# A change to a kernel

A Trainium2 kernel in raw Bass. Each change is traced through the code before it is run; then its result is given, and at the end why.

## The inputs

From the reference program:

~~~python
D_MODEL = 1024
BATCH = 1
SEQ = 512
DEPTH = 1
MEM_LEN = 256
CONV_WIDTH = D_MODEL // 2
CONV_K = 3
ATT_HEADS = 8
HEAD_DIM = 64
ATT_WIDTH = ATT_HEADS * HEAD_DIM
KV_GROUPS = 2
Q_PER_KV = ATT_HEADS // KV_GROUPS
KV_WIDTH = KV_GROUPS * HEAD_DIM
MIX_WIDTH = CONV_WIDTH + ATT_WIDTH
CMP_BLOCK = 32
CMP_STRIDE = 16
CMP_HIDDEN = 256
SLC_BLOCK = 64
N_SELECT = 16
WINDOW = 512
Q_BLOCK = 128
ROPE_THETA = 10000.0
X_HEADS = 4
X_HEAD_DIM = D_MODEL // X_HEADS
D_FF = -(-8 * D_MODEL // (3 * 256)) * 256
EPS = 1e-6
FORCE = 1e4
W_IN_COLS = 3 * CONV_WIDTH + ATT_WIDTH + 6 * KV_WIDTH + 3 * ATT_HEADS
DEPTH_2 = 2
N_HEADS = 16
N_KV_HEADS = 2
GROUP = N_HEADS // N_KV_HEADS
ROT_DIM = HEAD_DIM // 4
ROPE_THETA_2 = 500000.0
WINDOW_2 = 128
BLOCK = 128
CONV_CH = D_MODEL // 2
CONV_WIDTH_2 = 31
D_FF_2 = -(-(8 * D_MODEL) // (3 * 256)) * 256
Q_W = N_HEADS * HEAD_DIM
KV_W = N_KV_HEADS * HEAD_DIM
IN_W = Q_W + 2 * KV_W + 2 * CONV_CH + 2 * D_MODEL
_drawn_inputs = setup_inputs
def setup_inputs(seed=0):
    out = dict(first_inputs(seed))
    for name, value in second_inputs(seed + 1).items():
        if name != "x":
            out[name + "_2"] = value
    return out
def setup_inputs(seed=0):
    import zlib
    import numpy as np
    out = dict(_drawn_inputs(seed))
    spreads = {}
    factors = {'pe_kc': 4.572,
     'norm_mix_2': 8.0,
     'q_norm_2': 8.0,
     'k_norm_2': 8.0,
     'sinks_2': 8.0,
     'conv_b_2': 5.647,
     'conv_ln_g_2': 8.0,
     'conv_ln_b_2': 8.0,
     'norm_ffn_2': 4.779}
    for name, (base, spread) in spreads.items():
        noise = np.random.default_rng([zlib.crc32(name.encode()), seed]).standard_normal(out[name].shape)
        drawn = base * np.exp(spread * noise) if base else spread * noise
        out[name] = __import__('jax').numpy.asarray(drawn.astype(out[name].dtype))
    for name, factor in factors.items():
        out[name] = (out[name] * factor).astype(out[name].dtype)
    return out
~~~

## The kernel

This version passes the check below. Parts that the changes do not touch are left out, as marked.

~~~python
from contextlib import ExitStack
import concourse.bass as bass
from concourse import mybir
import numpy as np
F32 = mybir.dt.float32
F32R = mybir.dt.float32r
BF16 = mybir.dt.bfloat16
I32 = mybir.dt.int32
ALU = mybir.AluOpType
ACT = mybir.ActivationFunctionType
AX = mybir.AxisListType.X
P = 128
T = 512
D = 1024
DT = D // P
# ... lines 16 to 21 left out
LAYERS = 2
# ... lines 23 to 33 left out
UNITS = U_L + LAYERS * V_N
# ... lines 35 to 41 left out
LAYER_COLS = [("norm_mix", 8), ("norm_ffn", 8), ("q_norm", 1), ("k_norm", 1), ("sinks", 16),
# ... lines 43 to 49 left out
PACK_W = LAYER_BASE + LAYERS * LAYER_W + DT
# ... lines 51 to 64 left out
def build(nc, w, x, mem, pos, pack, tables, cmask, w2, wg, rope2, out):
    ctx = ExitStack()
    with ctx:
        def sem(name):
            return ctx.enter_context(nc.semaphore(name))
# ... lines 70 to 86 left out
        neg_sink = place("neg_sink", [P, LAYERS, 16])
# ... lines 88 to 93 left out
        h = place("h", [P, DT, T])
        act_at = [where[0]]
        y_ffn = place("y_ffn", [P, DT, T], F32, act_at)
        x_hi = place("x_hi", [P, DT, T], F32R)
        x_lo = place("x_lo", [P, DT, T], F32R)
# ... lines 99 to 145 left out
        memT = place("memT", [P, DT, MEM], F32, a)
        m_hi = place("m_hi", [P, DT, MEM], F32R, a)
        m_lo = place("m_lo", [P, DT, MEM], F32R, a)
        kx = place("kx", [P, DT, MEM], F32, a)
        vx = place("vx", [P, 2, D], F32, a)
        qx = place("qx", [P, DT, T], F32, a)
        yb = place("yb", [P, DT, T], F32, a)
# ... lines 153 to 168 left out
        sga = place("sga", [P, DT, T], F32, a)
        sgb = place("sgb", [P, DT, T], F32, a)
        o_hi = nc.alloc_sbuf_tensor_at("o_hi", [P, DT, T], F32R, offset=sg_at)
        o_lo = nc.alloc_sbuf_tensor_at("o_lo", [P, DT, T], F32R, offset=sg_at + DT * T * 4)
# ... lines 173 to 183 left out
        bank = ctx.enter_context(nc.psum_tensor("bank", [P, 8, T], F32))
# ... lines 185 to 192 left out
        raw_in = [sem(f"raw_in{s}") for s in range(SLOTS)]
        hi_ready, lo_ready, unit_done = sem("hi_ready"), sem("lo_ready"), sem("unit_done")
        x_in = [sem(f"x_in{k}") for k in range(5)]
        first_in, second_in, ident_in = sem("first_in"), sem("second_in"), sem("ident_in")
        first_gains_in, first_hi, first_lo = sem("first_gains_in"), sem("first_hi"), sem("first_lo")
        gains_in, out_done = sem("gains_in"), sem("out_done")
        const_ready, mask_ready = sem("const_ready"), sem("mask_ready")
        sq_ready, acc_ready, stat_done, std_ready, inv_ready, row_done, r_ready = (sem(n) for n in (
            "sq_ready", "acc_ready", "stat_done", "std_ready", "inv_ready", "row_done", "r_ready"))
        mem_hi, mem_lo = sem("mem_hi"), sem("mem_lo")
        pre_hi, pre_lo, h_ready, t_ready, y_ready = (sem(n) for n in (
            "pre_hi", "pre_lo", "h_ready", "t_ready", "y_ready"))
        NORM_MIX, NORM_MEM, NORM_MIXP, NORM_X, NORM_XP, NORM_F, NORM_FP, NORM_L = range(8)
        half_done = sem("half_done")
# ... lines 207 to 214 left out
        Y_BEFORE, H_BEFORE, H_LAYERS = (0, 8, 18), (0, 8, 24), 40
# ... lines 216 to 238 left out
        def sum_result_squares(pool, n):
            for k in range(1, 6):
                pool.wait_ge(sq_ready, squares_before(n) + k + 1)
                pool.wait_ge(acc_ready if k > 1 else stat_done, n * 7 + k - 1 if k > 1 else nth(n))
                pool.tensor_tensor(acc[:, :], sq[:, 0, :] if k == 1 else acc[:, :], sq[:, k % 2, :],
                                   ALU.add).then_inc(acc_ready, 3 if k == 5 else 1)
        def sum_squares(pool, n, width=T):
            for k in range(1, 8):
# ... lines 247 to 251 left out
                pool.tensor_tensor(acc[:, 0:width], sq[:, 0, 0:width] if k == 1 else acc[:, 0:width], sq[:, k % 2, 0:width],
                                   ALU.add).then_inc(acc_ready, 1)
# ... lines 254 to 312 left out
        def pre_norm_lo(dve, i, k, gain, layer=None):
            dve.wait_ge(pre_hi, pre_before(i) + k + 1)
            dve.scalar_tensor_tensor(out=x_lo[:, k, :], in0=h[:, k, :], scalar=col(gain, k, layer),
                                     in1=x_hi[:, k, :], op0=ALU.mult, op1=ALU.subtract).then_inc(pre_lo, 1)
# ... lines 317 to 369 left out
        def third_unit(pe, u, norm, before=0):
# ... lines 371 to 379 left out
        def linear_halves(pe, us, pre, q, n, norm):
# ... lines 381 to 383 left out
            for half in range(2):
                for k in range(8):
                    pe.wait_ge(pre_lo, pre_before(pre) + 8 * half + k + 1)
# ... lines 387 to 390 left out
                            mm.then_inc(unit_done, 1)
                    if half == 0 and k == 0:
                        half_columns(pe, n, 1)
                    if half == 0 and k == 2:
                        half_rows(pe, n, 1)
            pe.wait_ge(y_ready, Y_BEFORE[q] + 10)
            third_unit(pe, us[2], norm, 4)
        def tokens_major(pe, u, hi, lo, blocks, c0, n, bank_of):
            wh, wl = ki(w_hi, u.slot), ki(w_lo, u.slot)
            for b_ in blocks:
                bk, at = bank_of(b_)
                dst = bank[:, bk, at:at + n]
                for k in range(8):
                    xh, xl = hi[:, k, b_ * P:(b_ + 1) * P], lo[:, k, b_ * P:(b_ + 1) * P]
                    pe.matmul(dst, xh, wh[:, k, c0:c0 + n], start=(k == 0), stop=False)
                    pe.matmul(dst, xl, wh[:, k, c0:c0 + n], start=False, stop=False)
                    mm = pe.matmul(dst, xh, wl[:, k, c0:c0 + n], start=False, stop=(k == 7))
            return mm
        def units(eng, first, count, layer, body):
            turns = count // SLOTS
            if turns >= 2:
                with eng.Fori(0, turns) as i:
                    for s in range(SLOTS):
                        body(Unit(first + s, layer, i), s, i)
            else:
# ... lines 416 to 421 stand in the diff
            return j if i is None else i * SLOTS + j
        def pick(t, j, i):
            return t[:, j, :] if i is None else t[:, bass.ds(i * SLOTS + j, 1), :].rearrange("p o t -> p (o t)")
        def ffn_up_act(act, first, call, layer, ahead=False):
            def body(u, j, i):
                n = tile_of(j, i) + call * FT
                g, up = bank[:, 2 * u.slot, :], bank[:, 2 * u.slot + 1, :]
                if not ahead:
                    split_hi(act, Unit(u.n0 + SLOTS, layer, i))
                act.wait_ge(gu_scaled, n * 2 + 1)
                act.activation(silu[:, :], g, ACT.Silu).then_inc(silu_done, 1)
                act.wait_ge(f_ready, n + 1)
                act.activation(pick(f_hi, j, i), up, ACT.Copy).then_inc(f_hi_done, 1)
                if ahead and j < FT - 1:
                    split_hi(act, Unit(u.n0 + SLOTS + 1, layer, i))
            units(act, first, FT, layer, body)
        def ffn_up_dve(dve, first, norm, call, layer, ahead=False):
            def body(u, j, i):
                n = tile_of(j, i) + call * FT
                g, up = bank[:, 2 * u.slot, :], bank[:, 2 * u.slot + 1, :]
                dve.wait_ge(unit_done, u.n + 1)
                dve.wait_ge(r_ready, nth(norm) + 1)
                dve.tensor_tensor(g, g, rbc[:, :], ALU.mult).then_inc(gu_scaled, 1)
                dve.tensor_tensor(up, up, rbc[:, :], ALU.mult).then_inc(gu_scaled, 1)
                if not ahead:
# ... lines 447 to 453 left out
                    split_lo(dve, Unit(u.n0 + SLOTS + 1, layer, i))
            units(dve, first, FT, layer, body)
        def ffn_pe(pe, first, pre, norm, call, layer):
            us = [Unit(first + s, layer) for s in range(3)]
            if layer is None:
                linear_halves(pe, us, pre, 1, NORM_XP, norm)
            else:
                linear_joined(pe, us, lambda k: pe.wait_ge(pre_lo, pre_before(pre) + k + 1), norm)
            def body(u, j, i):
                pe.wait_ge(f_lo_done, tile_of(j, i) + call * FT + 1)
                linear(pe, u)
            units(pe, first + 3, FT - 3, layer, body)
            down = first + FT
            if layer is None:
                down_halves(pe, down)
                return
            with pe.Fori(0, 2) as i:
                for g in range(2):
                    for part in range(3):
                        u = Unit(down + g * 3 + part, layer)
                        n = i * 6 + u.n
                        if g == 0:
                            pe.wait_ge(f_lo_done, call * FT + (FT if part == 2 else FT - 2))
                        pe.wait_ge(lo_ready, n + 1)
                        ks = range(8 * part, min(8 * part + 8, FT))
# ... lines 479 to 484 stand in the diff
                for part in range(3):
                    u = Unit(down + g * 3 + part)
                    if g == 0:
                        pe.wait_ge(f_lo_done, FT if part == 2 else FT - 2)
                    if (g, part) == (3, 0):
                        pe.wait_ge(y_ready, Y_BEFORE[2] + 4)
                    pe.wait_ge(lo_ready, u.n + 1)
                    ks = range(8 * part, min(8 * part + 8, FT))
                    if g < 3:
                        for m in range(2):
                            for k in ks:
                                mm = products(pe, u, m, k - 8 * part, k, g % 2, k == 0, k == FT - 1, f_hi, f_lo)
                        mm.then_inc(unit_done, 1)
                        continue
                    for half in range(2):
                        for m in range(2):
                            for k in ks:
                                mm = products(pe, u, m, k - 8 * part, k, g, k == 0, k == FT - 1, f_hi, f_lo, HT,
                                              to=2 + 2 * half + m, at=half * HT)
                                if half and part == 2 and (m, k) == (0, 18):
                                    half_columns(pe, NORM_FP, 0)
                            if half and m:
                                mm.then_inc(unit_done, 1)
                            elif part == 2:
                                mm.then_inc(half_done, 1)
                            if half and part == 2 and m == 0:
                                half_rows(pe, NORM_FP, 0)
        block = ctx.enter_context(nc.Block())
        @block.sync
        def _(sp):
            sp.dma_start(w_raw[:, 0, 0:QUARTER], w[0, :, 0:QUARTER]).then_inc(first_in, 16)
            sp.dma_start(w_raw[:, 0, QUARTER:HALF], w[0, :, QUARTER:HALF]).then_inc(second_in, 16)
            sp.dma_start(w_raw[:, 0, HALF:], w[0, :, HALF:]).then_inc(raw_in[0], 16)
            sp.dma_start(gains[:, FIRST_GAINS:], pack[:, FIRST_GAINS:]).then_inc(gains_in, 16)
            sp.dma_start(ident[:, :], tables[:, 0:P]).then_inc(ident_in, 16)
            sp.dma_start(perm[:, :], tables[:, P:2 * P]).then_inc(ident_in, 16)
            sp.dma_start(w_raw[:, 1, :], w[1]).then_inc(raw_in[1], 16)
            sp.wait_ge(first_in, 16)
            sp.dma_start(pos_i[:, :], pos.to_broadcast([P, T])).then_inc(first_in, 16)
            sp.wait_ge(ident_in, 32)
            sp.dma_start(stage[:, 0:6 * P], cmask).then_inc(ident_in, 16)
            sp.dma_start(w_raw[:, 2, :], w[2]).then_inc(raw_in[2], 16)
            sp.dma_start(w2_s[:, :, :, :].rearrange("p a m d -> p (a m d)"), w2).then_inc(ident_in, 16)
            sp.dma_start(wg_s[:, :], wg).then_inc(ident_in, 16)
            with sp.Fori(1, UNITS // SLOTS) as i:
                for s in range(SLOTS):
                    sp.wait_ge(lo_ready, i * SLOTS + (s - 2))
                    sp.dma_start(w_raw[:, s, :], w[bass.ds(i * SLOTS + s, 1)].rearrange("o p c -> (o p) c"))\
                      .then_inc(raw_in[s], 16)
# ... lines 534 to 543 stand in the diff
            "square_r_ready", "fill_half", "fill_out", "hi_half", "lo_half"))
        setup_step, sin_ready = sem("setup_step"), sem("sin_ready")
        GATE_SPLIT, SINKS_NEGATED = 9, 10
        rot_done, rope_cos, rope_sin, rope_done, kx_ready = (sem(n) for n in (
            "rot_done", "rope_cos", "rope_sin", "rope_done", "kx_ready"))
        xf_ready, xc_hi_ready, xc_lo_ready, xf_pe, hid_ready, hid_turned, hc_ready = (sem(n) for n in (
            "xf_ready", "xc_hi_ready", "xc_lo_ready", "xf_pe", "hid_ready", "hid_turned", "hc_ready"))
        kc_step, vc_done, kc_rope, kcm_ready, kcm_dup, vblk_ready = (
            sem(n) for n in ("kc_step", "vc_done", "kc_rope", "kcm_ready", "kcm_dup", "vblk_ready"))
        conv_step, csq_ready, cstat_done, cstd_ready, cinv_ready, crow_done, cn_ready, mix_hi, mix_lo = (sem(n) for n in (
            "conv_step", "csq_ready", "cstat_done", "cstd_ready", "cinv_ready", "crow_done", "cn_ready", "mix_hi", "mix_lo"))
        c_sub, c_sum, c_w = sem("cmp_sub"), sem("cmp_sum"), sem("cmp_weight")
        j_s, j_max, j_neg, j_exp, j_rec, j_w, j_t, j_pta, j_ptd, j_pv, j_o = (sem("job_" + n) for n in (
            "scores", "max", "neg", "exp", "recip", "weight", "turned", "turned_copied_act",
            "turned_copied_dve", "pv", "out"))
        ao_sq, ao_std, ao_inv, ao_n, ao_t = (sem("attn_norm_" + n) for n in ("squares", "std", "inv", "scaled", "turned"))
        JOBS = QB * 8
        root_step, ROOT_STEPS = sem("root_step"), 3
        csq_added = sem("conv_squares_added")
        root_cols = [jcol[:, c:c + QB] for c in (10, 26, 42)]
        def inverse_root(pool):
            x_, y_, t_ = root_cols
            for n in range(ROOT_STEPS):
                pool.wait_ge(root_step, 4 * n + 3)
                pool.tensor_tensor(t_, y_, y_, ALU.mult).then_inc(root_step, 1)
                pool.wait_ge(root_step, 4 * n + 4)
                pool.tensor_tensor(t_, t_, x_, ALU.mult).then_inc(root_step, 1)
                pool.wait_ge(root_step, 4 * n + 5)
                pool.tensor_scalar(t_, t_, -0.5, 1.5, ALU.mult, ALU.add).then_inc(root_step, 1)
# ... lines 573 to 610 left out
        def rope_dve(dve, r):
# ... lines 612 to 617 left out
            dve.tensor_tensor(rope_tile(r), ctmp[:, r % 2, :], rot, ALU.add).then_inc(rope_done, 1)
# ... lines 619 to 642 left out
        def mixer1_pe(pe):
# ... lines 644 to 706 left out
            def compress_unit(kv, part):
                u = Unit((6, 9)[kv] + part)
                pe.wait_ge(lo_ready, u.n + 1)
                for k in range(8):
                    c, dst = 8 * part + k, bank[0:WINDOWS, 2 * kv, 0:2 * P]
# ... lines 712 to 893 left out
        def mixer1_act(act):
# ... lines 895 to 1070 left out
            for k in range(MEM_EARLY, DT):
# ... lines 1072 to 1077 left out
        def mixer1_dve(dve):
            dve.wait_ge(first_hi, 1)
            dve.tensor_tensor(quarter_of(w_lo, 0), quarter_of(w_raw, 0), quarter_of(w_hi, 0), ALU.subtract).then_inc(first_lo, 1)
            pre_norm_lo(dve, 0, 0, "mix_pre")
            dve.wait_ge(hi_half, 1)
            dve.tensor_tensor(quarter_of(w_lo, 1), quarter_of(w_raw, 1), quarter_of(w_hi, 1), ALU.subtract).then_inc(lo_half, 1)
            for k in range(1, DT):
                if k == 3:
                    split_lo_part(dve, Unit(0), 1, 0)
                pre_norm_lo(dve, 0, k, "mix_pre")
# ... lines 1088 to 1096 left out
            dve.tensor_scalar(sinT[:, :], ang, 1 / (2 * np.pi), ROUNDER, ALU.mult, ALU.add).then_inc(setup_step, 1)
            dve.wait_ge(setup_step, 3)
            dve.tensor_scalar(sinT[:, :], sinT[:, :], -ROUNDER, None, ALU.add).then_inc(setup_step, 1)
            for n, c in enumerate((C1, C2, C3)):
                dve.wait_ge(setup_step, 4 + n)
                dve.scalar_tensor_tensor(out=red, in0=sinT[:, :], scalar=-c, in1=ang if n == 0 else red,
                                         op0=ALU.mult, op1=ALU.add).then_inc(setup_step, 1)
# ... lines 1104 to 1126 left out
            for kv in range(2):
                pe_col = gains[:, _cols["pe_v" if kv else "pe_k"][0]:][:, 0:16]
                dve.tensor_tensor(xf[:, kv, :, :], xf[:, kv, :, :], pe_col.unsqueeze(2).to_broadcast([P, 16, WINDOWS]), ALU.add).then_inc(xf_pe, 1)
# ... lines 1130 to 1147 left out
            def conv_op(n):
# ... lines 1149 to 1157 left out
                elif step < 3:
                    ins = dve.scalar_tensor_tensor(out=cv[:, m, step:T], in0=z[:, m, 0:T - step], scalar=wk(2 - step),
                                                   in1=cv[:, m, step:T], op0=ALU.mult, op1=ALU.add)
# ... lines 1161 to 1173 left out
            dve.tensor_tensor(kc2[:, :, :], kc2[:, :, :], rot, ALU.add).then_inc(kc_rope, 1)
# ... lines 1175 to 1184 left out
            def c_softmax(i):
# ... lines 1186 to 1194 left out
                dve.tensor_tensor(e_c[:, i % 2, :].rearrange("p (e m c) -> p e m c", e=2, m=4), s,
                                  v(csm(i, 8)).unsqueeze(3).to_broadcast([P, 2, 4, 32]), ALU.add).then_inc(c_sub, 1)
            def c_weights(i):
                dve.wait_ge(j_exp, i + 1)
                dve.tensor_reduce(csm(i, 16), e_c[:, i % 2, :].rearrange("p (h c) -> p h c", c=32), AX, ALU.add).then_inc(c_sum, 1)
# ... lines 1200 to 1228 left out
            def combine(j):
# ... lines 1230 to 1236 left out
                for e in range(2):
# ... lines 1238 to 1243 left out
                    dve.scalar_tensor_tensor(out=o, in0=bank[:, 6, c0:c0 + HD], scalar=jsm(j, 8, e), in1=o,
                                             op0=ALU.mult, op1=ALU.add).then_inc(j_o, 1)
# ... lines 1246 to 1249 left out
            def root_seed():
                x_, y_, t_ = root_cols
                dve.wait_ge(cstat_done, 1)
                dve.tensor_scalar(x_, bank[:, 7, 0:QB], 1.0 / 512, EPS, ALU.mult, ALU.add).then_inc(root_step, 1)
# ... lines 1254 to 1256 left out
                dve.tensor_scalar(y_.bitcast(I32), t_.bitcast(I32), -1, 0x5f375a00, ALU.mult, ALU.add).then_inc(root_step, 1)
# ... lines 1258 to 1301 left out
            for k in range(MEM_EARLY, DT):
                memory_lo(k)
            inv_columns(dve, NORM_MEM, rcol_mem)
        kx_done, vx_done, qx_done = sem("kx_done"), sem("vx_done"), sem("qx_done")
        x_back, ox_hi, ox_lo = sem("x_back"), sem("ox_hi"), sem("ox_lo")
# ... lines 1307 to 1314 left out
        def cross_pe(pe):
            pe.wait_ge(mem_lo, DT)
# ... lines 1317 to 1327 left out
            def scores(j):
                i, hp = xjob(j)
                if j == 0:
                    pe.wait_ge(qx_done, 4)
                    pe.wait_ge(kx_done, DT)
# ... lines 1333 to 1340 left out
            def turn(j):
                pe.wait_ge(j_exp, X_2 + 2 * (j + 1))
                if j == 0:
                    pe.wait_ge(qx_done, DT)
# ... lines 1345 to 1419 left out
        def halves_act(act, q, n, y, y_gain, src, last, pre, pre_norm, gain, third, fourth=None):
# ... lines 1421 to 1432 left out
            def hi_half_of(half, k):
                act.wait_ge(h_ready, H_BEFORE[q] + 8 * half + k + 1)
# ... lines 1435 to 1455 left out
            for k in range(5, DT):
# ... lines 1457 to 1461 left out
            act.wait_ge(pre_lo, pre_before(pre) + DT + 4)
            for k in range(DT):
# ... lines 1464 to 1478 left out
        def post_norm_step(dve, q, k, y, gain, pre, pre_gain):
            if k < DT:
                dve.wait_ge(y_ready, 8 * q + k + 1)
                dve.tensor_tensor(y[:, k, :], y[:, k, :], rbc[:, :], ALU.mult).then_inc(t_ready, 1)
            if 0 <= k - 1 < DT:
                dve.wait_ge(t_ready, 8 * q + k)
                dve.scalar_tensor_tensor(out=h[:, k - 1, :], in0=y[:, k - 1, :], scalar=col(gain, k - 1), in1=h[:, k - 1, :],
                                         op0=ALU.mult, op1=ALU.add).then_inc(h_ready, 1)
            if k >= 2:
                dve.wait_ge(h_ready, 8 * q + k - 1)
                pre_norm_lo(dve, pre, k - 2, pre_gain)
        def post_norm_halves(dve, q, n, y, pre, pre_gain, third):
# ... lines 1491 to 1494 left out
            for half in range(2):
# ... lines 1496 to 1498 left out
                for i in range(len(parts) + 2):
# ... lines 1500 to 1504 left out
                    if 0 <= i - 1 < len(parts):
                        k, end = parts[i - 1]
                        dve.wait_ge(t_ready, done + end)
                        dve.tensor_tensor(h[:, k:end, cols], h[:, k:end, cols], y[:, k:end, cols], ALU.add).then_inc(h_ready, end - k)
                    for k in range(*(parts[i - 2] if i >= 2 else (0, 0))):
                        dve.wait_ge(h_ready, done + k + 1)
                        dve.wait_ge(pre_hi, pre_before(pre) + 8 * half + k + 1)
# ... lines 1512 to 1517 left out
        def cross_act(act):
# ... lines 1519 to 1522 left out
            for j in range(1, 8):
# ... lines 1524 to 1531 left out
                for k in ((j - 1,) if j < 7 else (6, 7)):
                    act.wait_ge(h_ready, k + 1)
# ... lines 1534 to 1572 left out
            for g in range(4):
                for part in range(3 if g < 3 else 2):
                    u = Unit(U_DN + 3 * g + part)
                    act.wait_ge(unit_done, u.n + 1)
                    if part == 2:
# ... lines 1578 to 1583 left out
            halves_act(act, 2, NORM_FP, y_ffn, "ffn_post", lambda half, m: bank[:, 2 + 2 * half + m, half_cols(half)], Unit(U_DN + 11),
                       3, NORM_L, "norm_mix", Unit(U_L + 2))
        def cross_dve(dve):
# ... lines 1587 to 1657 left out
            post_norm_halves(dve, 2, NORM_FP, y_ffn, 3, "norm_mix", Unit(U_L + 2))
        TABLES_BEFORE, pad_ready = 96, sem("pad_ready")
        l_u, l_ugs, l_sig, l_a, l_tap, l_q, l_vt, l_v_turned, l_v = (sem("l_" + n) for n in (
            "u", "ug_scaled", "sigmoid", "a", "tap", "q", "v_raw", "v_turned", "v"))
        q_sq, q_ss, q_std, q_inv, q_row, q_n, q_rot, q_cos, q_sin, q_rope, l_kx = (sem("l_" + n) for n in (
            "q_sq", "q_ss", "q_std", "q_inv", "q_row", "q_n", "q_rot", "q_cos", "q_sin", "q_rope", "kx"))
        l_gs, l_g = sem("l_gates_scaled"), sem("l_gates")
        q_tabs = sem("l_q_tables")
        ln_sum, ln_mu, ln_c, ln_sq, ln_add, ln_n, ln_y, ln_hi, ln_lo = (sem("ln_" + n) for n in (
            "sum", "mu", "centred", "squares", "squares_added", "normed", "silu", "hi", "lo"))
        co_done, co_ready, mg_sum, mg_hi, mg_lo = (sem("l_" + n) for n in ("co_done", "co_ready", "mg_sum", "mg_hi", "mg_lo"))
        A = {n: sem("a_" + n) for n in ("scores", "max", "exp", "rec", "scaled", "turned", "turned_copied",
                                        "pv", "gated")}
        sink_in = sem("a_sink_in")
        LJ = QB * 8
# ... lines 1673 to 1677 left out
        LAG_T, LAG_V = 3, 4
# ... lines 1679 to 1692 left out
        MERGE_HI_AT, MERGE_LO_AT = 29, 30
        OUT_AT = {32: (0,), 33: (1,), 34: (2,), 35: (3,)}
        STEPS = LJ + LAG_V
# ... lines 1696 to 1711 left out
        def layer_pe(pe, L):
            base = U_L
            norm, pre = L * 2 + NORM_L, L * 2 + 3
# ... lines 1715 to 1740 left out
            if L == 0:
                linear_halves(pe, us, pre, 2, NORM_FP, norm)
            else:
                linear_joined(pe, us, lambda k: pe.wait_ge(pre_lo, pre_before(pre) + k + 1), norm,
                              2, lambda: pe.wait_ge(h_ready, H_LAYERS + L * 16))
# ... lines 1746 to 1766 left out
            def fill_chunks(count):
                for f, k in FILL_TILES[at[0]:at[0] + count]:
                    if k == 0:
# ... lines 1770 to 1783 left out
                        else:
                            pe.wait_ge(co_ready, L * 8 + f - 7)
# ... lines 1786 to 1802 left out
            def scores(j):
# ... lines 1804 to 1809 left out
                if j >= 2:
                    pe.wait_ge(A["max"], (L * LJ + j - 1) * 2)
                c0, k0 = (P, 0) if i == 0 else (0, (i - 1) * P)
                for e in range(2):
                    keys = key_rows(lq[:, 8, :], lkx[:, :], e, g)[:, k0:(i + 1) * P]
                    pe.matmul(bank[:, score_bank(j) + e, c0:2 * P], lq[HD * e:HD * e + HD, tile, i * P:(i + 1) * P], keys,
                              start=True, stop=True).then_inc(A["scores"], 1)
            def turn(j):
                first = 1 if block_of(j) == 0 else 0
                pe.wait_ge(A["scaled"], L * LJ + j + 1)
                if j:
                    pe.wait_ge(A["turned_copied"], L * LJ + j)
# ... lines 1822 to 1824 left out
                mm.then_inc(A["turned"], 1)
            def values(j):
                i, g = block_of(j), j % 8 // 4
                first = 1 if i == 0 else 0
                pe.wait_ge(A["turned_copied"], L * LJ + j + 1)
                if j == 0:
                    pe.wait_ge(q_rope, L * 9 + 9)
                else:
                    pe.wait_ge(A["gated"], L * LJ + j)
# ... lines 1834 to 1837 left out
                mm.then_inc(A["pv"], 1)
# ... lines 1839 to 1846 left out
            for t in range(STEPS):
                if t < LJ:
# ... lines 1849 to 1851 left out
                if 0 <= t - LAG_T < LJ:
# ... lines 1853 to 1858 left out
                if t in OUT_AT:
                    if t == LJ:
                        pe.wait_ge(lo_ready, Unit(base + V_OUT + 1, L).n + 1)
                        pe.wait_ge(co_ready, L * 8 + 8)
                    out_products(((1, 1), (0, 0), (0, 1)), OUT_AT[t])
                if 0 <= t - LAG_V < LJ:
# ... lines 1865 to 1882 left out
        def layer_act(act, L):
            base = U_L
            norm, pre = L * 2 + NORM_L, L * 2 + 3
# ... lines 1886 to 1891 left out
            def gates(n):
                for m in range(2):
                    k, src = 2 * (n - V_GA) + m, bank[:, 2 * Unit(base + n, L).slot + m, :]
                    act.wait_ge(l_gs, L * 16 + k + 1)
                    act.activation((sga if k < 8 else sgb)[:, k % 8, :], src, ACT.Tanh, scale=0.5).then_inc(l_g, 1)
# ... lines 1897 to 1943 left out
            def exps(j):
                c0 = P if block_of(j) == 0 else 0
                act.wait_ge(sink_in, L * LJ + j + 1)
                for e in range(2):
                    act.wait_ge(A["max"], (L * LJ + j) * 2 + e + 1)
                    row = lprob[:, prob_at(j), e, c0:2 * P + 1]
                    act.activation(row, row, ACT.Exp, bias=asm(j, 0, e), scale=-1.0, accum_out=asm(j, 4, e)).then_inc(A["exp"], 1)
            def copy_turned(j):
                act.wait_ge(A["turned"], L * LJ + j + 1)
                if j >= 2:
                    act.wait_ge(A["pv"], L * LJ + j - 1)
                first = 1 if block_of(j) == 0 else 0
                act.activation(lprobT[:, j % 2, :, :].rearrange("p (e c) t -> p e c t", e=2)[:, :, first:, :],
                               bank[:, 4, :].rearrange("p (e c t) -> p e c t", e=2, c=2)[:, :, first:, :], ACT.Copy)\
                   .then_inc(A["turned_copied"], 1)
            def merged_hi(k):
                act.wait_ge(mg_sum, L * 8 + k + 1)
                act.activation(o_hi[:, k, :], sgb[:, k, :], ACT.Copy, scale=0.5).then_inc(mg_hi, 1)
            for t in range(STEPS):
                if 0 <= t - LAG_T < LJ:
                    copy_turned(t - LAG_T)
                if t < LJ:
                    exps(t)
                for f in FILL_END.get(t - 1, ()):
                    if f < 6:
                        act.wait_ge(l_gs, L * 16 + 10 + f + 1)
                        act.activation(sgb[:, 2 + f, :], sgb[:, 2 + f, :], ACT.Tanh, scale=0.5).then_inc(l_g, 1)
# ... lines 1971 to 1977 left out
                    act.wait_ge(cstat_done, L + 2)
                    act.activation(rcol_ln[:, :], bank[:, 7, 0:QB], ACT.Sqrt, bias=eps_c[:, 0:1], scale=1.0 / 512).then_inc(cstd_ready, 1)
                if t == AT_SILU:
                    for m in range(4):
                        act.wait_ge(ln_n, L * 4 + m + 1)
                        act.activation(cy[:, m, :], cy[:, m, :], ACT.Silu, bias=col("ln_b", m, L), scale=col("ln_g", m, L)).then_inc(ln_y, 1)
                if t == AT_HI:
                    for m in range(4):
                        act.wait_ge(ln_y, L * 4 + m + 1)
                        act.activation(c_hi[:, m, :], cy[:, m, :], ACT.Copy).then_inc(ln_hi, 1)
                if MERGE_HI_AT <= t:
                    merged_hi(t - MERGE_HI_AT)
            for k in range(STEPS - MERGE_HI_AT, DT):
                merged_hi(k)
            for j in range(4):
                if j < 3:
                    split_hi(act, Unit(base + V_OUT + j + 3, L))
                for k in (2 * j, 2 * j + 1):
                    act.wait_ge(h_ready, L * 16 + H_LAYERS + k + 1)
                    pre_norm_hi(act, pre + 1, norm + 1, k, "norm_ffn", L)
            split_hi(act, Unit(base + V_OUT + 6, L))
            std_columns(act, norm + 1)
            take_rows(act, norm + 1)
            ffn_up_act(act, base + V_GU, L + 1, L)
            for g in range(4):
# ... lines 2003 to 2009 stand in the diff
            base = U_L
            norm, pre = L * 2 + NORM_L, L * 2 + 3
            if L > 0:
                split_lo(dve, Unit(base + 2, L))
            inv_columns(dve, norm)
            dve.wait_ge(r_ready, nth(norm) + 1)
            done = [0]
            def taps(count):
                for s in range(done[0], done[0] + count):
                    half, tap = divmod(s // 2, TAPS)
                    m = 2 * half + s % 2
                    src, wt = la[:, m, tap:tap + T], col("taps", m * TAPS + tap, L)
                    if tap == 0:
                        dve.wait_ge(l_a, L * 4 + m + 1)
                        dve.wait_ge(pad_ready, L + 1)
                        dve.tensor_scalar(cy[:, m, :], src, wt, col("conv_b", m, L), ALU.mult, ALU.add).then_inc(l_tap, 1)
                    else:
                        dve.wait_ge(l_tap, L * 4 * TAPS + s - 1)
                        dve.scalar_tensor_tensor(out=cy[:, m, :], in0=src, scalar=wt, in1=cy[:, m, :],
                                                 op0=ALU.mult, op1=ALU.add).then_inc(l_tap, 1)
                done[0] += count
            def key_normed():
                dve.wait_ge(q_row, L + 1)
                dve.scalar_tensor_tensor(out=lq[:, 8, :], in0=lq[:, 8, :], scalar=col("k_norm", 0, L),
                                         in1=bank[:, STAT, :], op0=ALU.mult, op1=ALU.mult).then_inc(q_n, 1)
            def roped(p):
                for r in pairs(p):
# ... lines 2037 to 2041 left out
                    dve.tensor_tensor(lq[:, rope_at(r), :], lcos[:, r % 2, 0:T], rot, ALU.add).then_inc(q_rope, 1)
            for n in range(V_FILL):
# ... lines 2044 to 2057 left out
                if n < V_Q and n % 2:
                    for m in range(2):
# ... lines 2060 to 2063 left out
                        dve.scalar_tensor_tensor(out=dst, in0=bank[:, 2 * u.slot + m, :], scalar=1.0, in1=dst,
                                                 op0=ALU.add, op1=ALU.mult).then_inc(l_a, 1)
# ... lines 2066 to 2079 left out
            def softmax(j, o):
                j, o = j if j < LJ else None, o if 0 <= o < LJ else None
                if j is not None:
# ... lines 2083 to 2087 left out
                    if j >= 4:
                        dve.wait_ge(A["turned"], L * LJ + j - 3)
                    for e in range(2):
                        c = 2 * (j % 8) + e
                        dve.wait_ge(A["scores"], (L * LJ + j) * 2 + e + 1)
                        dve.tensor_tensor_reduce(lprob[:, prob_at(j), e, c0:2 * P], bank[:, score_bank(j) + e, c0:2 * P], mask_b[:, c0:2 * P],
                                                 query_factor(j, e), neg_sink[:, L, c:c + 1], ALU.add, ALU.min, asm(j, 0, e)).then_inc(A["max"], 1)
                if o is not None:
                    dve.wait_ge(A["exp"], (L * LJ + o + 1) * 2)
                    dve.reciprocal(asm(o, 12), asm(o, 4)).then_inc(A["rec"], 1)
            def gated(j):
                i, tile = block_of(j), j % 8
                dst = sga[:, tile, i * P:(i + 1) * P]
                dve.wait_ge(A["pv"], L * LJ + j + 1)
                if j == 0:
                    dve.wait_ge(l_g, L * 16 + 8)
                dve.scalar_tensor_tensor(out=dst, in0=dst, scalar=1.0, in1=bank[:, 6, 0:P], op0=ALU.add, op1=ALU.mult).then_inc(A["gated"], 1)
            def conv_gated(k):
                if k % 4 == 3:
                    dve.wait_ge(unit_done, L * V_N + base + V_CO + k // 4 + 1)
                else:
                    dve.wait_ge(co_done, L * 6 + k - k // 4 + 1)
                dve.wait_ge(l_g, L * 16 + (10 if k < 2 else 9 + k))
                dve.scalar_tensor_tensor(out=sgb[:, k, :], in0=sgb[:, k, :], scalar=1.0, in1=bank[:, FILL_BANK[6 + k], :],
                                         op0=ALU.add, op1=ALU.mult).then_inc(co_ready, 1)
            def merged_lo(k):
                dve.wait_ge(mg_hi, L * 8 + k + 1)
                dve.scalar_tensor_tensor(out=o_lo[:, k, :], in0=sgb[:, k, :], scalar=0.5, in1=o_hi[:, k, :],
                                         op0=ALU.mult, op1=ALU.subtract).then_inc(mg_lo, 1)
            taps(FIRST_TAPS)
            for t in range(STEPS):
# ... lines 2119 to 2124 stand in the diff
                    if f < 6:
                        if f % 2:
                            dve.wait_ge(unit_done, L * V_N + base + V_FILL + f // 2 + 1)
                        else:
                            dve.wait_ge(fill_half, L * 3 + 6 + f // 2 + 1)
# ... lines 2130 to 2135 stand in the diff
                if t < len(JOB_TAPS):
                    taps(JOB_TAPS[t])
                if t == AT_MEAN:
                    dve.wait_ge(ln_sum, L + 1)
                    dve.tensor_scalar(acc[:, :], bank[:, 5, :], 1.0 / 512, None, ALU.mult).then_inc(ln_mu, 1)
                for m in CENTRE_AT.get(t, ()):
                    dve.wait_ge(ln_mu, L + 1)
                    dve.tensor_tensor(cy[:, m, :], cy[:, m, :], acc[:, :], ALU.subtract).then_inc(ln_c, 1)
                if t == AT_INV:
                    dve.wait_ge(cstd_ready, L + 1)
                    dve.reciprocal(rcol_ln[:, :], rcol_ln[:, :]).then_inc(cinv_ready, 1)
                for m in NORM_AT.get(t, ()):
                    dve.wait_ge(crow_done, L + 2)
                    dve.wait_ge(ln_c, L * 4 + m + 1)
                    dve.tensor_tensor(cy[:, m, :], cy[:, m, :], bank[:, 5, :], ALU.mult).then_inc(ln_n, 1)
# ... lines 2151 to 2158 stand in the diff
                dve.tensor_tensor(h[:, k, :], h[:, k, :], src, ALU.add).then_inc(h_ready, 1)
            for j in range(4):
                u = Unit(base + V_OUT + j, L)
                dve.wait_ge(unit_done, u.n + 1)
                for m in range(2):
                    residual(2 * j + m, bank[:, 2 * u.slot + m, :])
                if j < 3:
                    split_lo(dve, Unit(u.n0 + 3, L))
                for k in (2 * j, 2 * j + 1):
                    pre_norm_lo(dve, pre + 1, k, "norm_ffn", L)
            split_lo(dve, Unit(base + V_OUT + 6, L))
            inv_columns(dve, norm + 1)
            ffn_up_dve(dve, base + V_GU, norm + 1, L + 1, L)
            for g in range(4):
# ... lines 2173 to 2185 stand in the diff
            cross_pe(pe)
            for L in range(LAYERS):
                layer_pe(pe, L)
        @block.scalar
        def _(act):
            mixer1_act(act)
            cross_act(act)
            for L in range(LAYERS):
                layer_act(act, L)
        @block.vector
        def _(dve):
            mixer1_dve(dve)
            cross_dve(dve)
            dve.tensor_scalar(neg_sink[:, :, :].rearrange("p l c -> p (l c)").rearrange("p (l c) -> p l c", l=LAYERS),
                              gains[:, LAYER_BASE:LAYER_BASE + LAYERS * LAYER_W].rearrange("p (l c) -> p l c", l=LAYERS)[:, :, _cols["sinks"][0] - LAYER_BASE:
                                                                                          _cols["sinks"][0] - LAYER_BASE + 16],
                              -1.0, None, ALU.mult).then_inc(setup_step, 1)
            dve.wait_ge(setup_step, SINKS_NEGATED)
            for L in range(LAYERS):
                layer_dve(dve, L)
        @block.gpsimd
        def _(pool):
            pool.memset(ones[:, :], 1.0).then_inc(const_ready, 1)
            pool.memset(picks[:, 1:].rearrange("p (a b) -> p a b", b=QB + 1)[:, :, 0:QB], 0.0)
            pool.memset(picks[:, 0:QB * QB:QB + 1], 1.0)
            pool.memset(eps_c[:, 0:1], EPS)
# ... lines 2212 to 2221 left out
            for m in range(1, 4):
# ... lines 2223 to 2225 left out
                pool.tensor_tensor(z[:, 0, :], z[:, 0, :], z[:, m, :], ALU.add).then_inc(csq_added, 1)
# ... lines 2227 to 2234 left out
            def sink_column(L, j):
                if j in (2, 3):
                    pool.wait_ge(q_rope, L * 9 + j + 6)
                if j >= 4:
                    pool.wait_ge(A["exp"], (L * LJ + j - 3) * 2)
                sinks = neg_sink[:, L, 2 * (j % 8):2 * (j % 8) + 2]
                pool.tensor_copy(lprob[:, prob_at(j), :, 2 * P], sinks).then_inc(sink_in, 1)
            def scaled(L, j):
                c0 = P if block_of(j) == 0 else 0
                row = lprob[:, prob_at(j), :, c0:2 * P]
                pool.wait_ge(A["exp"], (L * LJ + j + 1) * 2)
                pool.wait_ge(A["rec"], L * LJ + j + 1)
                pool.tensor_tensor(row, row, asm(j, 12).unsqueeze(2).to_broadcast([P, 2, 2 * P - c0]), ALU.mult).then_inc(A["scaled"], 1)
            def merged(L, k):
                pool.wait_ge(A["gated"], L * LJ + 3 * 8 + k + 1)
                pool.wait_ge(co_ready, L * 8 + k + 1)
                pool.tensor_tensor(sgb[:, k, :], sgb[:, k, :], sga[:, k, :], ALU.add).then_inc(mg_sum, 1)
            def sums_of_squares(L, which):
                for n in which:
                    a_, b_ = ((0, 1), (2, 3), (0, 2))[n]
                    pool.wait_ge(ln_sq, L * 4 + max(a_, b_) + 1)
                    if n == 2:
                        pool.wait_ge(ln_add, L * 3 + 2)
                    pool.tensor_tensor(conv_squares(a_), conv_squares(a_), conv_squares(b_), ALU.add).then_inc(ln_add, 1)
            for L in range(LAYERS):
                pool.wait_ge(unit_done, L * V_N + U_L)
                pool.tensor_tensor(la[:, :, 0:PAD], ones_pad, ones_pad, ALU.subtract).then_inc(pad_ready, 1)
                pool.wait_ge(ident_in, TABLES_BEFORE + L * 16 + 16)
                for t in range(9):
                    if t == 0:
                        pool.wait_ge(q_n, L + 1)
                    if t == 1:
                        pool.wait_ge(q_tabs, L * 2 + 1)
                    if t >= 2:
                        pool.wait_ge(q_rope, L * 9 + t - 1)
                    pool.tensor_tensor(lcos[:, t % 2, 0:T], lq[:, rope_at(t), :], cos_q[:, :] if t else cos2, ALU.mult).then_inc(q_cos, 1)
                for j in range(LJ + 1):
                    if j == 0:
                        pool.wait_ge(setup_step, SINKS_NEGATED)
                        pool.wait_ge(q_ss, L * 9 + 9)
                    if j < LJ:
                        sink_column(L, j)
                    if j in (6, 7):
                        sums_of_squares(L, (0,) if j == 6 else (1, 2))
                    if j > 0:
                        scaled(L, j - 1)
                    if j > 28:
# ... lines 2282 to 2288 stand in the diff
    part = weight[:, cols].reshape(k, P, len(cols)).transpose(1, 0, 2)
    out = []
    for c in range(0, k, rows):
        u = np.zeros((P, rows, UNIT // rows), np.float32)
        m = min(rows, k - c)
        u[:, :m, :len(cols)] = part[:, c:c + m]
        out.append(u.reshape(P, UNIT))
    return out
def spans(weight, lo, hi, rows=8, order=None):
    step = UNIT // rows
    cols = np.arange(lo, hi) if order is None else np.asarray(order)
    return [u for c in range(0, len(cols), step) for u in unit_pack(weight, cols[c:c + step], rows)]
def ffn_units(gate_up, down):
    out = []
    for j in range(FT):
        out += unit_pack(gate_up, np.r_[j * P:(j + 1) * P, FF + j * P:FF + (j + 1) * P])
    return out + spans(down, 0, D)
def tiles(v):
    v = np.asarray(v)
    return v.reshape(-1, P).T
def feature_major(a):
    return np.ascontiguousarray(a.T.reshape(-1, P, a.shape[0]).transpose(1, 0, 2).reshape(P, -1))
def rotation(half, width):
    m = np.zeros((P, P), np.float32)
    for head in range(0, P, HD):
# ... lines 2314 to 2317 left out
def kernel(**inputs):
# ... lines 2319 to 2332 left out
    for l in range(LAYERS):
# ... lines 2334 to 2350 left out
    for l in range(LAYERS):
# ... lines 2352 to 2355 left out
    cols.append(np.zeros((P, DT), np.float32))
# ... lines 2357 to 2381 left out
    out = nc.dram_tensor("out_d", (P, DT * T), F32, kind="ExternalOutput").ap()
    build(nc, out=out.rearrange("p (k t) -> p k t", k=DT), **aps)
    res = run_bass_kernel_spmd(nc, [{n + "_d": a for n, a in arrays.items()}], core_ids=[0])
    y = res.results[0]["out_d"].reshape(P, DT, T).transpose(2, 1, 0).reshape(1, T, D)
    return np.ascontiguousarray(y)
~~~

## The check

Each version is built for the chip and then run in the instruction-level simulator with its race detector on. The run must end, and the outputs must be finite and agree with the reference within bounds. A version can fail by a data race, a semaphore race, a deadlock, NaN or inf, wrong values, a read of memory that it has not written, or a refusal by the build. The simulator fills memory that was never written with NaN and refuses most reads of bytes that still belong to an earlier tile.

## Change 1, to the kernel above

~~~diff
--- before.py
+++ after.py
@@ -416,6 +416,7 @@
                 turns = 0
             for j in range(turns * SLOTS, count):
                 body(Unit(first + j, layer), j, None)
+        down_first = sem("down_first")
         gu_scaled, silu_done, f_ready, f_hi_done, f_lo_done = (sem(n) for n in (
             "gate_up_scaled", "silu_done", "f_ready", "f_hi_done", "f_lo_done"))
         def tile_of(j, i):
@@ -479,6 +480,8 @@
                         for m in range(2):
                             for k in ks:
                                 mm = products(pe, u, m, k - 8 * part, k, g, k == 0, k == FT - 1, f_hi, f_lo)
+                            if part == 2 and m == 0:
+                                mm.then_inc(down_first, 1)
                         mm.then_inc(unit_done, 1)
         def down_halves(pe, down):
             for g in range(4):
@@ -534,10 +537,10 @@
             for s in range(2):
                 sp.wait_ge(lo_ready, UNITS - SLOTS + 1 + s)
                 sp.dma_start(w_raw[:, s, :], w[UNITS + s]).then_inc(raw_in[s], 16)
-            for k in range(0, DT, 2):
-                sp.wait_ge(h_ready, H_LAYERS + 16 * LAYERS - DT + k + 2)
-                sp.dma_start(out[:, k:k + 2, :], h[:, k:k + 2, :]).then_inc(out_done, 16)
-            sp.wait_ge(out_done, 16 * (DT // 2))
+            for k in range(DT):
+                sp.wait_ge(h_ready, H_LAYERS + 16 * LAYERS - DT + k + 1)
+                sp.dma_start(out[:, k, :], h[:, k, :]).then_inc(out_done, 16)
+            sp.wait_ge(out_done, 16 * DT)
         q_ready, kv_ready, vtok_ready, gate_step, gate_ready = (sem(n) for n in (
             "q_ready", "kv_ready", "vtok_ready", "gate_step", "gate_ready"))
         square_r_ready, fill_half, fill_out, hi_half, lo_half = (sem(n) for n in (
@@ -2003,7 +2006,7 @@
                 for part in range(3):
                     if g < 3 or part < 2:
                         split_hi(act, Unit(base + V_DN + 3 * g + part + 3, L))
-                for k in (2 * g, 2 * g + 1):
+                for k in (2 * g, 2 * g + 1) if L + 1 < LAYERS else ():
                     act.wait_ge(h_ready, L * 16 + H_LAYERS + 8 + k + 1)
                     pre_norm_hi(act, pre + 2, norm + 2, k, "norm_mix", L + 1)
         def layer_dve(dve, L):
@@ -2119,6 +2122,11 @@
                 softmax(t, t - 1)
                 if 0 <= t - LAG_V < LJ:
                     gated(t - LAG_V)
+                if t == STEPS - 1:
+                    dve.wait_ge(A["gated"], L * LJ + LJ)
+                    dve.wait_ge(mg_sum, L * 8 + 7)
+                    dve.wait_ge(co_ready, L * 8 + 8)
+                    dve.tensor_tensor(sgb[:, 7, :], sgb[:, 7, :], sga[:, 7, :], ALU.add).then_inc(mg_sum, 1)
                 if t == 2:
                     roped(4)
                 for f in FILL_END.get(t, ()):
@@ -2130,6 +2138,8 @@
                         dve.tensor_tensor(sgb[:, 2 + f, :], bank[:, FILL_BANK[f], :], rbc[:, :], ALU.mult).then_inc(l_gs, 1)
                     else:
                         conv_gated(f - 6)
+                if MERGE_LO_AT <= t:
+                    merged_lo(t - MERGE_LO_AT)
                 if t - 1 in L_SPLIT_AT:
                     n, p = L_SPLIT_AT[t - 1]
                     split_lo_part(dve, Unit(base + n, L), p, L * 6 + 6 + n - 16)
@@ -2151,8 +2161,6 @@
                 for m in LO_AT.get(t, ()):
                     dve.wait_ge(ln_hi, L * 4 + m + 1)
                     dve.tensor_tensor(c_lo[:, m, :], cy[:, m, :], c_hi[:, m, :], ALU.subtract).then_inc(ln_lo, 1)
-                if MERGE_LO_AT <= t:
-                    merged_lo(t - MERGE_LO_AT)
             for k in range(STEPS - MERGE_LO_AT, DT):
                 merged_lo(k)
             def residual(k, src):
@@ -2173,13 +2181,15 @@
                 for part in range(3):
                     u = Unit(base + V_DN + 3 * g + part, L)
                     if part == 2:
+                        dve.wait_ge(down_first, L * 4 + g + 1)
+                        residual(2 * g, bank[:, 2 * (g % 2), :])
                         dve.wait_ge(unit_done, u.n + 1)
-                        for m in range(2):
-                            residual(2 * g + m, bank[:, 2 * (g % 2) + m, :])
+                        residual(2 * g + 1, bank[:, 2 * (g % 2) + 1, :])
                     if g < 3 or part < 2:
                         split_lo(dve, Unit(u.n0 + 3, L))
-                for k in (2 * g, 2 * g + 1):
-                    pre_norm_lo(dve, pre + 2, k, "norm_mix", L + 1)
+                if L + 1 < LAYERS:
+                    for k in (2 * g, 2 * g + 1):
+                        pre_norm_lo(dve, pre + 2, k, "norm_mix", L + 1)
         @block.tensor
         def _(pe):
             mixer1_pe(pe)
@@ -2282,7 +2292,7 @@
                         merged(L, j - 29)
                 for k in range(LJ - 28, DT):
                     merged(L, k)
-                for n in (1, 2):
+                for n in (1, 2) if L + 1 < LAYERS else (1,):
                     sum_squares(pool, L * 2 + NORM_L + n)
 def unit_pack(weight, cols, rows=8):
     k = weight.shape[0] // P
~~~

### Trace

**Step 1. The hunks in order.**
- New semaphore `down_first`.
- `ffn_pe`, layer path: the last product of `m == 0` in `part == 2` increments `down_first`.
- `sync` tail: eight one-tile stores of `h` in place of four two-tile ones; waits on `h_ready` and `out_done`.
- `layer_act` tail: the next layer's `pre_norm_hi` only while `L + 1 < LAYERS`.
- `layer_dve`, attention loop: at `t == STEPS - 1`, waits on `A["gated"]`, `mg_sum` and `co_ready`, then an add of `sga[:, 7, :]` into `sgb[:, 7, :]` with a `mg_sum` increment.
- `merged_lo` moves up within the iteration.
- `layer_dve` down projection: `residual(2 * g, ...)` starts on `down_first`; the last layer's `pre_norm_lo` goes.
- Pool: `sum_squares` for `n = 2` only when another layer follows.

**Step 2. `down_first`.** Do the counts match?
PE runs `with pe.Fori(0, 2) as i` over `for g in range(2)`, so four increments per layer. DVE waits for `L * 4 + g + 1`: 1, 2, 3, 4 for L = 0 and 5 to 8 for L = 1.
For g = 0, DVE reads bank 0 while PE still writes bank 1 for m = 1; for g = 1 it reads bank 2 beside bank 3. The Trainium skill's page on PSUM says accesses to different banks run clean together, and that matmuls finish in program order, so the last `m == 0` product closes that bank. The second residual still follows `unit_done`. Reuse of bank 0 by g = 2 comes behind further `lo_ready` waits on `split_lo`s that DVE issues after these residuals. Nothing wrong appears here.

**Step 3. Output stores.** `h_ready` thresholds are 40 + 32 - 8 + k + 1 = 65 to 72. The second layer's down residuals supply increments 40 + 16 + 8 + k + 1 = 65 to 72, one per tile in k order. Each store waits for its own tile, and the final wait 16 * 8 = 128 equals eight increments of 16. This matches.

**Step 4. Last-layer removals.** With LAYERS = 2, at L = 1 both `pre_norm_hi` and `pre_norm_lo` go, along with the Pool sum for `n = 2`, which waits on `sq_ready` and `stat_done`. Producer and consumer leave together. The body of `pre_norm_hi` is left out, so its own increments cannot be checked line by line. In the printed order, no layer body follows L = 1.

**Step 5. Can the added DVE waits block?** T = 512 and P = 128 give QB = 4, hence LJ = 32 and STEPS = 36. The block runs at t = 35.
- `A["gated"]` must reach L * 32 + 32. DVE has just issued `gated(31)`, since 35 - 4 = 31. Met.
- `co_ready` must reach L * 8 + 8. PE at `t == LJ` waits for that value before it issues `values(28)`, and `gated(28)` at DVE t = 32 needs that `pv`. All eight `conv_gated` calls must therefore precede t = 32; `FILL_END` itself is left out. Met.
- `mg_sum` must reach 7 for L = 0. Pool issues `merged(L, 6)`, which needs `gated` 31 and `co_ready` 7, both earlier. Met.
So there is no deadlock at this place.

**Step 6. The moved `merged_lo`.** At t = 30 it runs k = 0 and needs `mg_hi` 1. ACT issues `merged_hi(0)` at its t = 29, which needs `mg_sum` 1; Pool supplies it at j = 29 after `scaled(L, 28)`. That needs the reciprocal of job 28, issued by DVE at t = 29. All of that precedes DVE t = 30, so the move alone does not block. At t = 35, k = 5 needs `gated` 30, issued at t = 34 - 1 = 33 for job 29. Fine.

**Step 7. Who else adds tile 7?** The new DVE line is `dve.tensor_tensor(sgb[:, 7, :], sgb[:, 7, :], sga[:, 7, :], ALU.add).then_inc(mg_sum, 1)`. It makes sense only if Pool stops at k = 6. Pool's lines are:
`if j > 28: merged(L, j - 29)` for j = 29 to 32, giving k = 0, 1, 2, 3; then
`for k in range(LJ - 28, DT): merged(L, k)`, which is `range(4, 8)`, giving k = 4, 5, 6, 7.
The last hunk shows this loop as unchanged context. Pool therefore still issues `merged(L, 7)`, the same in-place add on the same bytes.

**Step 8. Is there any order between the two adds?** Pool's `merged(L, 7)` waits for `gated` 32 and `co_ready` 8, which come from `gated(31)` and `conv_gated(7)`, not from the DVE add. DVE's add waits for `mg_sum` 7, the increment of Pool's `merged(L, 6)`. Pool goes on from k = 6 to k = 7 with no wait on DVE's add. DVE never waits for Pool's eighth add before its own. Once `mg_sum` is 7, both engines read and write `sgb[:, 7, :]` with nothing between them. The engines synchronise only through semaphores, as the Trainium skill's architecture overview says. This is a read-write and write-write race on SBUF, present in L = 0 on every schedule.

**Step 9. What follows from it.** `mg_sum` gains nine per layer instead of eight. ACT's `merged_hi(7)` waits for 8, which either eighth increment can meet; it may then read `sgb[:, 7, :]` while the other add is in flight. It also writes `o_hi`, which sits at `sg_at`, apparently over the gate storage; the placement line of `sg_at` is left out. At L = 1, `merged_hi(0)` waits for `mg_sum` 9, already met by the surplus, so it can run before Pool's `merged(1, 0)`. If both adds land in turn, tile 7 holds its attention part twice, which is a wrong value.

**Step 10. Weighing.** The first fault met is the pair of unordered in-place adds on `sgb[:, 7, :]` in layer 0, certain from the printed lines because Pool's range still ends at `DT`. The ambiguous `mg_sum` threshold of 8 is met with or just after those accesses, and wrong values come later. The other hunks hold in the printed lines. The forecast is a data race reported on `sgb`, with a semaphore race on `mg_sum` as the nearest alternative.

Verdict before the run: it fails with a data race (chance of passing: 3 in 100).

### Result

The version failed with a data race.

~~~text
RaceCondition: Single-core race (core 0)
READ(sgb_129) without proper synchronization with prior op WRITE(sgb_129) which is Pool instruction #170, but this READ is only synchronized with Pool instructions through #169.
Prior Instruction I-15386 :  PL TensorTensor wait:S[l_co_ready]>=8 out=[dt.float32@sgb_129_set+3584:[[4096, 128], [1, 512]]] in=[dt.float32@sgb_129_set+3584:[[4096, 128], [1, 512]], dt.float32@sga_128_set+3584:[[4096, 128], [1, 512]]] op=AluOpType.add  update:S[l_mg_sum]++1
Current Instruction I-13762 : DVE TensorTensor wait:S[l_co_ready]>=8 out=[dt.float32@sgb_129_set+3584:[[4096, 128], [1, 512]]] in=[dt.float32@sgb_129_set+3584:[[4096, 128], [1, 512]], dt.float32@sga_128_set+3584:[[4096, 128], [1, 512]]] op=AluOpType.add  update:S[l_mg_sum]++1
~~~

## Why change 1 failed

Another version passed the same check. Against the failing version:

~~~diff
--- before.py
+++ after.py
@@ -2290,7 +2290,7 @@
                         scaled(L, j - 1)
                     if j > 28:
                         merged(L, j - 29)
-                for k in range(LJ - 28, DT):
+                for k in range(LJ - 28, DT - 1):
                     merged(L, k)
                 for n in (1, 2) if L + 1 < LAYERS else (1,):
                     sum_squares(pool, L * 2 + NORM_L + n)
~~~

The change adds a DVE add, `dve.tensor_tensor(sgb[:, 7, :], sgb[:, 7, :], sga[:, 7, :], ALU.add).then_inc(mg_sum, 1)`, but Pool keeps its own add of tile 7. `for k in range(LJ - 28, DT)` with LJ = 32 and DT = 8 still gives k = 4, 5, 6, 7.

DVE waits for `mg_sum` at `L * 8 + 7`, which Pool's `merged(L, 6)` meets. Pool's `merged(L, 7)` waits only for `gated` and `co_ready`, so nothing orders the two adds. The message names the pair: Pool's write of `sgb_129_set+3584` (3584 = 7 * 512), instruction #170, and DVE's read, synchronised only through #169. The printed `l_co_ready` >= 8 places both in layer 0.

In the original kernel the Pool add stood alone, with `merged_hi(7)` behind its increment. The repair ends the range at `DT - 1`: Pool adds k = 0 to 6, DVE adds tile 7 after the seventh increment, and `mg_sum` gains eight per layer again. That cures the fault.

The fault would matter on a chip too: the architecture page says engines synchronise only through semaphores, and even if the adds ran in turn, tile 7 could gain `sga` twice (not run). The deciding rule, that two engines' accesses to the same bytes, at least one of them a write, need a semaphore order, comes from that page and the message.

The trace in hindsight. Step 7 decided it, by running the unchanged Pool loop out to k = 7; step 8 showed that no wait orders the pair. The result settles the race and its layer. The surplus `mg_sum` increment and the doubled value of step 9 were not run; the passing version has neither, with seven Pool increments and one from DVE per layer. Step 4 rested on the left-out body of `pre_norm_hi` and on the waits of `sum_squares`, which are left out too, step 5 partly on the left-out `FILL_END`, and step 9 on the left-out placement of `sg_at`. The pass of the repaired version shows no failure in the simulator from the other hunks.

To carry over. When a change moves one trip of a loop to another engine, run the old engine's loop to its last index to see that it gave that trip up, and recount the shared semaphore's increments per layer.
